# A change to a kernel

A Trainium2 kernel in raw Bass. Each change is traced through the code before it is run; then its result is given, and at the end why.

## The inputs

From the reference program:

~~~python
D_MODEL = 1024
BATCH = 1
SEQ = 128
DEPTH = 2
DEC_BATCH = 1
DEC_SEQ = 256
PAST_LEN = 128
GRID_W = 64
N_Q_HEADS = 8
N_KV_HEADS = 2
GQA_GROUP = N_Q_HEADS // N_KV_HEADS
HEAD_DIM = 64
AXIS_DIM = HEAD_DIM // 2
ATTN_WIDTH = N_Q_HEADS * HEAD_DIM
KV_WIDTH = N_KV_HEADS * HEAD_DIM
ROPE_THETA = 10000.0
Q_BLOCK = 128
HGRN_HEADS = 4
HGRN_K = 128
HGRN_V = 128
HGRN_WIDTH = HGRN_HEADS * HGRN_K
HGRN_CHUNK = 64
N_EXPERTS = 16
N_GROUPS = 4
EXPERTS_PER_GROUP = N_EXPERTS // N_GROUPS
TOP_K = 2
D_FF = 512
EPS = 1e-6
IN_WIDTHS = (ATTN_WIDTH, KV_WIDTH, KV_WIDTH, HGRN_WIDTH, HGRN_WIDTH, HGRN_WIDTH, HGRN_WIDTH, HGRN_WIDTH, D_MODEL, D_MODEL)
IN_COLS = ATTN_WIDTH + 2 * KV_WIDTH + 5 * HGRN_WIDTH + 2 * D_MODEL
kernel_name = 'hybrid_gqa_hgrn2_moe_diffusion_step'
F32 = jnp.float32
_drawn_inputs = setup_inputs
def setup_inputs(seed: int = 0) -> dict:
    key = jax.random.key(seed)
    ks = jax.random.split(key, 32)
    def nrm(k, shape, scale=1.0):
        return jax.random.normal(k, shape, F32) * scale
    return {
        'x_prompt': nrm(ks[0], (BATCH, SEQ, D_MODEL)),
        'x_sample': nrm(ks[1], (DEC_BATCH, DEC_SEQ, D_MODEL)),
        'cache_k': nrm(ks[2], (DEC_BATCH, DEPTH, N_KV_HEADS, PAST_LEN, HEAD_DIM)),
        'cache_v': nrm(ks[3], (DEC_BATCH, DEPTH, N_KV_HEADS, PAST_LEN, HEAD_DIM)),
        'state_fwd': nrm(ks[4], (DEC_BATCH, DEPTH, HGRN_HEADS, HGRN_K, HGRN_V), 0.5),
        'state_bwd': nrm(ks[5], (DEC_BATCH, DEPTH, HGRN_HEADS, HGRN_K, HGRN_V), 0.5),
        'c': nrm(ks[6], (DEC_BATCH, D_MODEL)),
        'c_ctx': nrm(ks[7], (D_MODEL,)),
        'norm1_w': 1.0 + nrm(ks[8], (DEPTH, D_MODEL), 0.02),
        'norm2_w': 1.0 + nrm(ks[9], (DEPTH, D_MODEL), 0.02),
        'w_mod': nrm(ks[10], (DEPTH, D_MODEL, 6 * D_MODEL), 0.5 * D_MODEL ** -0.5),
        'b_mod': nrm(ks[11], (DEPTH, 6 * D_MODEL), 0.02),
        'w_in': nrm(ks[12], (DEPTH, D_MODEL, IN_COLS), D_MODEL ** -0.5),
        'q_norm_w': 1.0 + nrm(ks[13], (DEPTH, HEAD_DIM), 0.02),
        'k_norm_w': 1.0 + nrm(ks[14], (DEPTH, HEAD_DIM), 0.02),
        'hgrn_lb_fwd': 1.0 + nrm(ks[15], (DEPTH, HGRN_WIDTH), 0.1),
        'hgrn_lb_bwd': 1.0 + nrm(ks[16], (DEPTH, HGRN_WIDTH), 0.1),
        'hgrn_norm_w': 1.0 + nrm(ks[17], (DEPTH, HGRN_V), 0.02),
        'w_br_attn': nrm(ks[18], (DEPTH, ATTN_WIDTH, D_MODEL), ATTN_WIDTH ** -0.5),
        'w_br_hgrn': nrm(ks[19], (DEPTH, HGRN_WIDTH, D_MODEL), HGRN_WIDTH ** -0.5),
        'w_out': nrm(ks[20], (DEPTH, D_MODEL, D_MODEL), D_MODEL ** -0.5),
        'w_router': nrm(ks[21], (D_MODEL, N_EXPERTS), D_MODEL ** -0.5),
        'b_router': nrm(ks[22], (N_EXPERTS,), 0.01),
        'w_exp_gate': nrm(ks[23], (DEPTH, N_EXPERTS, D_MODEL, D_FF), D_MODEL ** -0.5),
        'w_exp_up': nrm(ks[24], (DEPTH, N_EXPERTS, D_MODEL, D_FF), D_MODEL ** -0.5),
        'w_exp_down': nrm(ks[25], (DEPTH, N_EXPERTS, D_FF, D_MODEL), D_FF ** -0.5),
    }
def setup_inputs(seed=0):
    import zlib
    import numpy as np
    out = dict(_drawn_inputs(seed))
    spreads = {}
    factors = {'cache_k': 3.142,
     'state_fwd': 8.0,
     'state_bwd': 8.0,
     'norm1_w': 2.798,
     'q_norm_w': 8.0,
     'k_norm_w': 2.86,
     'hgrn_norm_w': 4.239}
    for name, (base, spread) in spreads.items():
        noise = np.random.default_rng([zlib.crc32(name.encode()), seed]).standard_normal(out[name].shape)
        drawn = base * np.exp(spread * noise) if base else spread * noise
        out[name] = __import__('jax').numpy.asarray(drawn.astype(out[name].dtype))
    for name, factor in factors.items():
        out[name] = (out[name] * factor).astype(out[name].dtype)
    return out
~~~

## The kernel

This version passes the check below. Parts that the changes do not touch are left out, as marked.

~~~python
from contextlib import ExitStack
import numpy as np
import concourse.bass as bass
from concourse import mybir
F32 = mybir.dt.float32
I32 = mybir.dt.int32
U8 = mybir.dt.uint8
ALU = mybir.AluOpType
ACT = mybir.ActivationFunctionType
AX = mybir.AxisListType
P = 128
D = 1024
KC = D // P
NT = 3
TOK = NT * P
DEPTH = 2
# ... lines 17 to 19 left out
NE, NG, EPG = 16, 4, 4
FF = 512
BLK = 64
EPS = 1e-6
GRID_W = 64
ROPE_THETA = 10000.0
MAX_EXTRA = 12
YROWS = (NE + MAX_EXTRA) * BLK
# ... lines 28 to 34 stand in the diff
MOD_LEV = 8
COL_MODS = [0, 1, 2, 3, 12, 13, 14, 15]
ROW_MODS = [m for m in range(DEPTH * MODS) if m not in COL_MODS]
# ... lines 38 to 46 left out
MIX_UNITS = [mix_units(L) for L in range(DEPTH)]
# ... lines 48 to 86 left out
UNIT_SLOT = [unit_slots(L)[0] for L in range(DEPTH)]
SLOT_LOADS = [[UNIT_SLOT[L].count(s) for s in range(9)] for L in range(DEPTH)]
EXPERT_LOADS = [6] * 3 + [5] * 6
FIRST_EXPERTS = [[4, 5] + sorted(range(MIX_SLOTS), key=lambda s: unit_slots(L)[1][s]) for L in range(DEPTH)]
# ... lines 91 to 94 left out
                                     + [("i", t) for t in range(NT)] + [("g", 0), ("g", 1)])}
NLEV = 7
LEV_STEPS = NLEV + 1
# ... lines 98 to 104 stand in the diff
C_ID, C_TRI, C_ONE, C_IOTA, C_E64, C_OB, C_BEFORE, C_COS, C_SIN, C_SEL = 0, 128, 256, 384, 448, 464, 480, 496, 624, 752
NCONST = 784
def shape_constants():
    c = np.zeros((P, NCONST), np.float32)
# ... lines 109 to 111 left out
    c[:, C_IOTA:C_IOTA + BLK] = np.arange(BLK)
    c[:, C_E64:C_E64 + NE] = BLK * np.arange(NE)
    c[:, C_OB:C_OB + NE] = (NE - 1) * BLK - BLK * np.arange(NE)
# ... lines 115 to 133 left out
def build(nc, a, o):
# ... lines 135 to 137 left out
    y_scr = nc.dram_tensor("y_scr", [YROWS, D], F32, kind="Internal").ap()
    x_scr = nc.dram_tensor("x_scr", [XROWS, D], F32, kind="Internal").ap()
    with ExitStack() as ctx:
        def sb(name, shape, dt=F32):
            return ctx.enter_context(nc.sbuf_tensor(name, shape, dt))
        def sem(name):
            return ctx.enter_context(nc.semaphore(name))
        ring = sb("ring", [P, 6, 4096])
        xs = sb("xs", [P, NT, D])
        rows_nw = sb("rows_nw", [P, (NT + 1) * D])
        hT_gen = sb("hT_gen", [P, KC * TOK + 9240])
        modb = sb("modb", [P, 3, 2, D])
# ... lines 150 to 152 left out
        gen = hT_gen[:, KC * TOK:KC * TOK + 9240]
# ... lines 154 to 176 left out
        wgt = sb("wgt", [P, 2, NT])
        nov = sb("nov", [1, NE], I32)
# ... lines 179 to 181 left out
        iota = const[:, C_IOTA:C_IOTA + BLK]
        S = ring[:, 4:6, :].rearrange("p a b -> p (a b)")
# ... lines 184 to 194 left out
        MB = modb[:, 0:2].rearrange("p a b c -> p (a b c)")
# ... lines 196 to 200 left out
        qh = gen[:, 0:1536]
        kg = [gen[:, 1536:3072], gen[:, 3072:4608]]
        Cflat = [gen[:, 4608:6156], gen[:, 6156:7704]]
        Cs = [c.rearrange("p (s t) -> p s t", s=SEG) for c in Cflat]
        v_rows = gen[:, 7704:9240].rearrange("p (t c) -> p t c", t=NT)
# ... lines 206 to 210 left out
        mergedS = gen[:, 4608:4608 + KC * TOK].rearrange("p (j t) -> p j t", j=KC)
        gs = gen[:, 2560:3328].rearrange("p (b t) -> p b t", b=2)
        wo_tmp = gen[:, 3328:4352].rearrange("p (b c) -> p b c", b=2)
        weights = [ring[:, s, :] for s in range(6)] + [MB, hT_gen[:, 0:4096], rows_nw[:, :]]
        off = [4096 - KC * TOK]
        def g(n):
            off[0] += n
# ... lines 218 to 223 stand in the diff
        gsil, actb = g(256), g(256)
        aT = g(256).rearrange("p (k s) -> p k s", k=4)
        ysb = [g(512) for _ in range(3)]
# ... lines 227 to 229 left out
        posm = g(NT * NE).rearrange("p (t e) -> p t e", t=NT)
        rlog = y_o[:, 0:TOK]
        sc, sel, rank, top, oh0, oh1, selm, pos, t48, idxa = [g(NT * NE) for _ in range(10)]
# ... lines 233 to 240 stand in the diff
        pX = [ctx.enter_context(nc.psum_tensor(f"pX{i}", [P, 512], F32)) for i in range(4)]
        bank = [pG[0][:, :], pG[1][:, :], pS[:, 0, :], pS[:, 1, :]] + [x[:, :] for x in pX]
        landed = [sem(f"landed{s}") for s in range(9)]
# ... lines 244 to 260 left out
        y_scaled = sem("y_scaled")
        mods_in = sem("mods_in")
        gate_in = sem("gate_in")
# ... lines 264 to 331 left out
        e_gather = sem("e_gather")
        e_xT01 = sem("e_xT01")
        x_zero = sem("x_zero")
        x_put = sem("x_put")
        x_got = [sem(f"x_got{b}") for b in range(3)]
# ... lines 337 to 339 left out
        e_xT = sem("e_xT")
        e_gate = sem("e_gate")
        e_up = sem("e_up")
        e_silu = sem("e_silu")
        e_act = sem("e_act")
        e_aTp = sem("e_aTp")
        e_aT = sem("e_aT")
        e_down = sem("e_down")
        e_y = sem("e_y")
        e_ydma = [sem(f"e_ydma{b}") for b in range(3)]
        v_pe = sem("v_pe")
        v_dve = sem("v_dve")
        v_act = sem("v_act")
        v_gate = sem("v_gate")
# ... lines 354 to 359 stand in the diff
        out_done = sem("out_done")
        block = ctx.enter_context(nc.Block())
        def loads_before(L, s):
# ... lines 363 to 367 left out
        def landed_e(L, s, p):
            return 16 * (loads_before(L, s) + SLOT_LOADS[L][s]) + (p + 1) * 16
# ... lines 370 to 393 left out
        def bc(ap, shape, axis):
            return ap.unsqueeze(axis).broadcast_to(shape)
        @block.sync
        def _(sp):
# ... lines 398 to 406 left out
            def unit(L, name):
# ... lines 408 to 423 left out
                sp.dma_start(dst, src).then_inc(landed[s], 16)
            def expert(L, e, s0, part):
# ... lines 426 to 431 left out
                return sp.dma_start(dst, src).then_inc(landed[s0 + part], 16)
            def count_further(e):
                sp.reg_add(ov, ov, sp.value_load(nov[0:1, bass.ds(e, 1)], min_val=0, max_val=5))
            def further_done(e, gate_and_up=False):
                count_further(e)
                sp.wait_ge(v_pe, sp.snap(ov) * 4 + (V0 - 2 if gate_and_up else V0))
            for L in range(DEPTH):
                for n, name in enumerate(MIX_UNITS[L]):
                    if n >= MIX_SLOTS:
                        sp.wait_ge(group, gno(L, last_group(MIX_UNITS[L][held_before(L, n)])) + 1)
                    elif L > 0:
                        if n == 0:
                            sp.wait_ge(e_down, L * NE - 2)
                            further_done(NE - 3)
                        if n == 1:
                            sp.wait_ge(e_down, L * NE)
                            count_further(NE - 2)
                            further_done(NE - 1)
                            sp.wait_ge(yg_in[NT - 1], 32 * L)
                    unit(L, name)
                    if (L, name) == (0, ("ff", 0)):
                        sp.wait_ge(zeroed, 1)
# ... lines 454 to 459 stand in the diff
                        sp.dma_start(x_scr[XROWS - BLK:XROWS, :].rearrange("p (a c) -> p a c", a=4),
                                     bc(zeros[0:BLK, :], [BLK, 4, 256], 1)).then_inc(x_zero, 16)
                for slot in FIRST_EXPERTS[L]:
# ... lines 463 to 465 left out
                    elif slot == MIX_SLOTS:
                        sp.wait_ge(o_T, NT * (L + 1))
                        if L == 0:
                            for s in (*e_ydma[0:2], v_dma):
                                sp.wait_ge(s, Y0)
                            sp.wait_ge(x_zero, X0)
# ... lines 472 to 477 left out
                sp.wait_ge(e_gather, 2 * (L + 1))
                sp.wait_ge(x_put, 16 * 2 * NT * (L + 1))
                if L > 0:
                    sp.wait_ge(y_all, L)
                    sp.wait_ge(e_xTp, NLOAD * L)
                for row, dst, s in ((NE, xrow_o, xo_first), *((e, xrow[e % 3], x_got[e % 3]) for e in (2, 3, 4))):
                    for hf in range(2):
                        sp.dma_start(dst[BLK * hf:BLK * (hf + 1), :],
                                     x_scr[row * BLK:(row + 1) * BLK, 512 * hf:512 * (hf + 1)]).then_inc(s, 16)
                expert(L, 2, 6, 2)
                def behind(p, c):
                    n, e, s0 = p * 3 + c, p * 3 + (c + 3), 3 * (c % 3)
                    sp.wait_ge(e_gate, p * 3 + (L * NE + c + 1))
                    further_done(n, gate_and_up=True)
                    expert(L, e, s0, 0)
                    sp.wait_ge(e_up, p * 3 + (L * NE + c + 1))
                    expert(L, e, s0, 1)
                    sp.wait_ge(e_down, p * 3 + (L * NE + c + 1))
                    sp.wait_ge(v_pe, sp.snap(ov) * 4 + V0)
# ... lines 497 to 501 left out
            sp.wait_ge(x_done, NT * (DEPTH - 1) + 1)
            sp.dma_start(y_prompt[0], xs[:, 0, :]).then_inc(out_done, 16)
            for t in range(1, NT):
                sp.wait_ge(x_done, NT * (DEPTH - 1) + t + 1)
                sp.dma_start(y_sample[0, (t - 1) * P:t * P, :], xs[:, t, :]).then_inc(out_done, 16)
            sp.wait_ge(out_done, 16 * NT)
            sp.wait_ge(st_stored, 16 * 2 * DEPTH)
            sp.wait_ge(kv_stored, 16 * 2 * DEPTH)
        @block.gpsimd
        def _(pool):
            own = [0]
            def link(ins):
                own[0] += 1
                ins.then_inc(pool_own, 1)
                pool.wait_ge(pool_own, own[0])
            def load_norm(L):
                pool.dma_start(nw[:, :], a["norm2_w"][L:L + 1, :].broadcast_to([P, D])).then_inc(nw_in, 16)
            def load_mod(L, v, dst, s):
                for cnd in range(2):
                    src = bc(mod_scr[L, 2 * v:2 * v + 2, cnd, :], [P, 2, 512], 0)
                    pool.dma_start(modb[:, dst, cnd, :].rearrange("p (a n) -> p a n", a=2), src).then_inc(s, 16)
# ... lines 523 to 529 left out
            for L in range(DEPTH):
# ... lines 531 to 604 left out
                for t in range(NT):
                    pool.wait_ge(sg_mul, NT * L + t + 1)
                    s4 = sg[:, t, :].rearrange("p (h v) -> p h v", h=HH)
                    pool.tensor_tensor(s4, s4, bc(hnw[:, L, :], [P, HH, HK], 1), ALU.mult).then_inc(sg_ready, 1)
# ... lines 609 to 612 left out
                load_mod(L, 2, 2, gate_in)
# ... lines 614 to 621 left out
                load_mod(L, 5, 2, gate_in)
                pool.wait_ge(x_zero, X0)
                pool.wait_ge(route_ready, L + 1)
                for t in range(NT):
# ... lines 626 to 633 stand in the diff
                                                bass.IndirectOffsetOnAxis(ap=idx[:, c, t:t + 1], axis=0)
                                                ).then_inc(yg_in[t], 16)
        @block.scalar
        def _(act):
# ... lines 638 to 640 left out
            act.sem_inc(e_silu, 1)
            act.sem_inc(e_y, 1)
# ... lines 643 to 645 left out
            act.activation(prow[0:16, :], prow[0:16, :], ACT.Silu).then_inc(prow_silu, 1)
            act.wait_ge(lb_ready, 1)
            act.activation(lbe[:, 1:3, :], lbe[:, 1:3, :], ACT.Exp).then_inc(lb_ready, 1)
            act.wait_ge(landed[0], 16)
            act.dma_start(xs[:, 0, :], a["x_prompt"][0]).then_inc(x_in, 16)
            act.dma_start(xs[:, 1:3, :], a["x_sample"][0].rearrange("(t p) c -> p t c", p=P)).then_inc(x_in, 16)
# ... lines 652 to 654 left out
            def mod_copy(L, m):
# ... lines 656 to 660 left out
                act.copy(mod_parts(m), ps).then_inc(mod_evac, 1)
            def parts_store(m):
# ... lines 663 to 665 left out
                act.dma_start(part_scr[b].rearrange("q c n -> (q c) n"),
                              modb[0:P:16, 2, 0, 512 * b:512 * (b + 1)]).then_inc(part_out[b], 16)
# ... lines 668 to 698 left out
            def scale_y(L, t):
                act.wait_ge(yg_in[t], 32 * (L + 1))
                y0 = results[:, t, 0, :]
                act.activation(y0, y0, ACT.Identity, scale=wgt[:, 0, t:t + 1]).then_inc(y_scaled, 1)
            def norm1_square(L, t):
                if L == 0:
                    act.wait_ge(x_in, 32)
                else:
                    act.wait_ge(x_done, NT * (L - 1) + t + 1)
# ... lines 708 to 726 left out
            def att(L, k):
# ... lines 728 to 737 left out
                if 1 <= k <= ATT_STEPS:
# ... lines 739 to 742 left out
                    act.copy(PT[:, 1, 0:nk], bank[5][:, 0:nk]).then_inc(at_PTa, 1)
# ... lines 744 to 749 left out
            for L in range(DEPTH):
                if L == 0:
                    for m in range(2):
                        mod_copy(L, m)
                    for t in range(NT):
                        norm1_square(L, t)
                    for m in range(2, MOD_FIRST):
# ... lines 757 to 763 stand in the diff
                for t in range(min(L, 1), NT):
                    norm1_out(L, t)
                for h in range(HH - 1):
# ... lines 767 to 770 left out
                for gk in range(NKV):
                    act.copy(kT[:, gk, :], bank[5 + gk]).then_inc(kT_ready, 1)
# ... lines 773 to 798 left out
                for t in range(NT):
                    ps = sync_group(L, ("i", t))
                    act.copy(v_rows[:, t, :], ps).then_inc(vrow_ready, 1)
# ... lines 802 to 851 left out
                act.activation(sc, bank[3][:, 0:NT * NE], ACT.Sigmoid).then_inc(rt_sc, 1)
                for hf in range(2):
                    act.wait_ge(e_gather, 2 * L + hf + 1)
                    act.copy(xT01[:, :, 4 * hf:4 * hf + 4, :],
                             bank[4 * hf].rearrange("p (k e s) -> p e k s", k=4, e=2)).then_inc(e_xT01, 1)
                act.wait_ge(route_ready, L + 1)
                act.reg_mov(further_l, 0)
                def expert_of(p, c, load=True):
                    n = p * 3 + (L * NE + c)
                    b = c % 3
                    act.wait_ge(e_gate, n + 1)
                    act.wait_ge(e_act, n + 1)
                    act.activation(gsil, bank[2][:, 0:256], ACT.Silu).then_inc(e_silu, 1)
                    act.wait_ge(e_down, n + 1)
                    act.wait_ge(e_ydma[b], p * 32 + ((c // 3 + L * YS[b]) * 32 + YB[b]))
                    act.copy(ysb[b], bank[1]).then_inc(e_y, 1)
                    act.wait_ge(e_y, n + 2)
                    for hf in range(2):
                        act.dma_start(y_scr[bass.ds(p * (3 * BLK) + c * BLK, BLK), 512 * hf:512 * (hf + 1)],
                                      ysb[b][BLK * hf:BLK * (hf + 1), :]).then_inc(e_ydma[b], 16)
                    if load:
                        act.wait_ge(e_xTp, p * 3 + (NLOAD * L + c))
                        for hf in range(2):
# ... lines 875 to 881 stand in the diff
                            act.wait_ge(v_gate, b + 1)
                            act.activation(gsil, bank[6][:, 0:256], ACT.Silu).then_inc(v_act, 1)
                            row = act.snap(further_l, min_val=0, max_val=MAX_EXTRA - 1) * BLK + NE * BLK
                            for hf in range(2):
                                act.dma_start(xrow_o[BLK * hf:BLK * (hf + 1), :],
                                              x_scr[bass.ds(row + BLK, BLK), 512 * hf:512 * (hf + 1)]).then_inc(xo_got, 16)
                            act.wait_ge(v_dve, b * 4 + 5)
                            for hf in range(2):
                                act.dma_start(y_scr[bass.ds(row, BLK), 512 * hf:512 * (hf + 1)],
                                              y_o[BLK * hf:BLK * (hf + 1), :]).then_inc(v_dma, 16)
                            act.reg_add(further, further, 1)
                            act.reg_add(further_l, further_l, 1)
                expert_of(0, 0, False)
# ... lines 895 to 909 stand in the diff
            def link(ins):
                own[0] += 1
                ins.then_inc(dve_own, 1)
                dve.wait_ge(dve_own, own[0])
# ... lines 914 to 918 left out
            dve.sem_inc(e_act, 1)
            dve.sem_inc(v_dve, 1)
            dve.memset(half[:, :], -0.5)
            dve.memset(brow[:, :, :], 0.0)
            dve.memset(zeros, 0.0).then_inc(zeroed, 1)
            dve.wait_ge(prow_T, 1)
            for cnd in range(2):
                ins = dve.tensor_copy(cst[:, :, cnd, :], bc(bank[2][:, 8 * cnd:8 * cnd + 8], [P, KC, 16], 2))
# ... lines 927 to 966 left out
            def mod_rows(m):
# ... lines 968 to 972 left out
                dve.tensor_tensor(r, r, mbias[:, l, m % MODS - MOD_FIRST, :],
                                  ALU.add).then_inc(mod_summed, 1)
# ... lines 975 to 978 left out
            def norm1_mean(L, t):
                dve.wait_ge(sq_done, NT * 2 * L + t + 1)
                dve.tensor_scalar(stat[:, t:t + 1], stat[:, t:t + 1], 1.0 / D, EPS, ALU.mult,
                                  ALU.add).then_inc(ms_done, 1)
            def norm1_rows(L, t):
                dve.wait_ge(rstd_done, 2 * NT * L + t + 1)
                dve.tensor_scalar(hrow[:, t, :], xs[:, t, :], stat[:, t:t + 1], None, ALU.mult).then_inc(h_ready, 1)
            def norm1_out(L, t):
                cnd = min(t, 1)
                dve.wait_ge(hT_made, 2 * NT * 2 * L + 2 * t + 1)
                for k in range(4):
                    ins = dve.tensor_scalar(hT[:, k, t * P:(t + 1) * P],
                                            bank[2 + 2 * t][:, P * k:P * (k + 1)],
# ... lines 992 to 1007 stand in the diff
                                  ALU.add).then_inc(ms_done, 1)
                dve.wait_ge(rstd_done, NT * (2 * L + 1) + t + 1)
                h = hrow[:, t, :].rearrange("p (k c) -> p c k", k=KC)
                x, scale, shift = (v.rearrange("p (c k) -> p c k", k=KC)
                                   for v in (xs[:, t, :], modb[:, 1, min(t, 1), :], modb[:, 0, min(t, 1), :]))
                link(dve.scalar_tensor_tensor(h, x, stat[:, t:t + 1], scale, ALU.mult, ALU.mult))
                dve.tensor_tensor(h, h, shift, ALU.add).then_inc(h_ready, 1)
# ... lines 1015 to 1038 left out
            def lev(L, s):
                lev_mask(L, s - 2)
                if s == 0:
                    dve.wait_ge(C_ready, 2 * (L + 1))
                    dve.tensor_tensor(LR[0][0], kg[0], kg[1], ALU.add).then_inc(lv_W, 1)
# ... lines 1044 to 1076 left out
            for L in range(DEPTH):
                if L == 0:
# ... lines 1079 to 1086 left out
                    norm1_out(L, 0)
                    mod_cols(3)
                    for t in range(1, NT):
# ... lines 1090 to 1110 stand in the diff
                    norm1_out(L, 2)
                for d in range(2):
                    dve.memset(Cs[d][:, :, 0:1], 0.0)
                for n in range(2 * NT):
# ... lines 1115 to 1127 left out
                    dve.tensor_scalar(ms, ms, 1.0 / HD, EPS, ALU.mult, ALU.add).then_inc(qk_ms, 1)
# ... lines 1129 to 1142 left out
                for d, kind in enumerate(("ff", "fb")):
                    for h in range(HH):
                        dve.wait_ge(f_sig, 2 * HH * L + HH * d + h + 1)
                        x = kg[d][:, h * TOK:(h + 1) * TOK]
                        dve.tensor_scalar(x, x, omT[:, L, d, h:h + 1], lbT[:, L, d, h:h + 1], ALU.mult,
                                          ALU.add).then_inc(f_done, 1)
# ... lines 1149 to 1156 left out
                    dve.tensor_scalar(kg[d], kg[d], -1.0, 1.0, ALU.mult, ALU.add).then_inc(C_ready, 1)
# ... lines 1158 to 1236 left out
                def xT_view(dst):
                    return dst.rearrange("p (a c) s -> p c a s", a=2)
                def xT_src(b):
                    return bank[b].rearrange("p (c a s) -> p c a s", c=4, a=2)
# ... lines 1241 to 1252 left out
                def t3(x):
                    return x.rearrange("p (t e) -> p t e", t=NT)
                def ranks(out, x, n):
# ... lines 1256 to 1260 left out
                    before = const[:, C_BEFORE:C_BEFORE + 16]
# ... lines 1262 to 1279 left out
                dve.tensor_tensor(selm, oh0, oh1, ALU.add).then_inc(rt_sel, 1)
# ... lines 1281 to 1293 left out
                link(dve.tensor_tensor(Pm[:, :, :, :], iota.unsqueeze(1).unsqueeze(1).broadcast_to([P, NT, 2, BLK]),
                                       posm[:, :, 0:2].unsqueeze(3).broadcast_to([P, NT, 2, BLK]),
                                       ALU.is_equal))
                dve.sem_inc(e_P, 1)
                link(dve.tensor_scalar(novf, cnt, float(BLK), None, ALU.is_gt))
                for b in range(2, TOK // BLK):
                    link(dve.scalar_tensor_tensor(novf, cnt, float(BLK * b), novf, ALU.is_gt, ALU.add))
                dve.tensor_copy(nov[:, :], novf[0:1, :])
                link(dve.tensor_tensor_scan(ovs, ones[:, 0:NE], novf, 0.0, ALU.mult, ALU.add))
                link(dve.tensor_tensor(ovs, ovs, novf, ALU.subtract))
                link(dve.scalar_tensor_tensor(ob, ovs, float(BLK), const[:, C_OB:C_OB + NE], ALU.mult, ALU.add))
                link(dve.scalar_tensor_tensor(t3(idxa), t3(pos), float(BLK), bc(ob, [P, NT, NE], 1),
                                              ALU.is_ge, ALU.mult))
                link(dve.tensor_tensor(idxa, idxa, pos, ALU.add))
                link(dve.tensor_tensor(t3(idxa), t3(idxa), bc(const[:, C_E64:C_E64 + NE], [P, NT, NE], 1), ALU.add))
                for c, oh in enumerate((oh0, oh1)):
                    link(dve.tensor_tensor(t48, idxa, oh, ALU.mult))
# ... lines 1311 to 1333 stand in the diff
                                              ALU.mult).then_inc(v_dve, 1)
                            dve.wait_ge(v_pe, b * 4 + 6)
                            dve.tensor_copy(aT_dst(aT_o), aT_src(6)).then_inc(v_dve, 1)
                            dve.wait_ge(v_pe, b * 4 + 7)
# ... lines 1338 to 1351 stand in the diff
                return pe.transpose(out, in_, ident[0:n, 0:n])
            def unit_in(L, name):
                s, n = landed_n(L, name)
                pe.wait_ge(landed[s], n)
# ... lines 1356 to 1369 left out
            def mod(L, m):
                w = unit_in(L, ("mod", m))
                ps = start_group(L, ("mod", m))
                if m == 0:
                    pe.wait_ge(layer_in, 16 * DEPTH)
# ... lines 1375 to 1415 left out
            def idle_products(n, b):
                for _ in range(n):
                    pe.matmul(bank[b], ident, const[:, 0:512], start=True, stop=True)
# ... lines 1419 to 1479 left out
            def block64(dst_gate, dst_up, x, wg, wu):
                last = []
                for dst, w in ((dst_gate, wg), (dst_up, wu)):
                    if w is None:
                        continue
                    for k in range(KC):
                        for hf in range(2):
                            ins = pe.matmul(dst[64 * hf:64 * hf + 64, 0:256], x[:, k, :], w[:, k, 256 * hf:256 * (hf + 1)],
                                            start=(k == 0), stop=(k == KC - 1))
                    last.append(ins)
                return last[-1]
# ... lines 1491 to 1496 left out
            def down64(dst, x, w):
                for k in range(4):
                    for hf in range(2):
                        ins = pe.matmul(dst[64 * hf:64 * hf + 64, :], x[:, k, :], w[:, k, 512 * hf:512 * (hf + 1)],
                                        start=(k == 0), stop=(k == 3))
                return ins
            def turn(dst, src, n, c0=0):
                for c in range(c0, n):
                    ins = transpose(dst[:, P * c:P * (c + 1)], src[:, P * c:P * (c + 1)])
                return ins
            further = pe.alloc_register("pe_further")
            pe.reg_mov(further, 0)
            pe.sem_inc(v_pe, V0)
            pe.wait_ge(setup_in, 16 * 6)
            pe.wait_ge(prow_silu, 1)
            transpose(bank[2][:, 0:48], prow[:, :], 48).then_inc(prow_T, 1)
# ... lines 1513 to 1520 stand in the diff
                            idle_products(3 if m == 0 else 2, 7)
                        else:
# ... lines 1523 to 1542 left out
                for t in range(NT):
                    pe.wait_ge(qk_ready, 2 * NT * L + t + 1)
                    turn(bank[2 + t], Q[:, t, :], 4).then_inc(qk_T, 1)
# ... lines 1546 to 1612 left out
                for t in range(NT):
                    pe.wait_ge(o_ready, NT * L + t + 1)
                    turn(bank[3 + t], orow[:, t, :], 4).then_inc(o_T, 1)
# ... lines 1616 to 1649 left out
                for t in range(NT + 1):
                    before = list(range(min(t, NT)))
# ... lines 1652 to 1662 left out
                for hf in range(2):
                    gather01(bank[4 * hf], hf).then_inc(e_gather, 1)
                pe.wait_ge(e_xT01, 2 * (L + 1))
                def expert_of(p, c, turned=True):
                    n = p * 3 + (L * NE + c)
                    b = c % 3
                    s0, nth = 3 * b, p + c // 3
                    wg, wu = (weights[s0 + i].rearrange("p (k n) -> p k n", k=KC) for i in range(2))
                    wd = weights[s0 + 2].rearrange("p (k n) -> p k n", k=4)
                    pe.wait_ge(landed[s0], landed_e(L, s0, nth))
                    pe.wait_ge(e_silu, n + 1)
                    block64(bank[2], None, xT[b], wg, None).then_inc(e_gate, 1)
                    pe.wait_ge(landed[s0 + 1], landed_e(L, s0 + 1, nth))
                    pe.wait_ge(e_act, n + 1)
                    block64(None, bank[3], xT[b], None, wu).then_inc(e_up, 1)
                    if turned:
                        pe.wait_ge(x_got[(b + 1) % 3], p * 32 + 32 * (NLOAD // 3 * L + 1))
                        turn(bank[4], xrow[(b + 1) % 3], 2)
                    pe.wait_ge(e_act, n + 2)
                    turn(bank[5], actb, 2).then_inc(e_aTp, 1)
                    if turned:
                        turn(bank[4], xrow[(b + 1) % 3], 4, 2).then_inc(e_xTp, 1)
                    pe.wait_ge(e_aT, n + 1)
                    pe.wait_ge(landed[s0 + 2], landed_e(L, s0 + 2, nth))
# ... lines 1687 to 1694 stand in the diff
                            pe.wait_ge(xo_got, done * 32 + 1)
# ... lines 1696 to 1714 stand in the diff
_OUTS = [(1, P, D), (1, 2 * P, D), (1, DEPTH, NKV, P, HD), (1, DEPTH, NKV, P, HD),
         (1, DEPTH, HH, HK, HK), (1, DEPTH, HH, HK, HK)]
def kernel(**inputs):
# ... lines 1718 to 1735 left out
~~~

## The check

Each version is built for the chip and then run in the instruction-level simulator with its race detector on. The run must end, and the outputs must be finite and agree with the reference within bounds. A version can fail by a data race, a semaphore race, a deadlock, NaN or inf, wrong values, a read of memory that it has not written, or a refusal by the build. The simulator fills memory that was never written with NaN and refuses most reads of bytes that still belong to an earlier tile.

## Change 1, to the kernel above

~~~diff
--- before.py
+++ after.py
@@ -28,7 +28,8 @@
 XROWS = YROWS + BLK
 FAR = 10000.0
 NLOAD = NE - 1
-YS = [(NE + 2 - b) // 3 for b in range(3)]
+IDLE_TURN = 7
+YS = [(NE + 1 - b) // 3 for b in range(3)]
 MODS = 12
 MOD_FIRST = 4
 MOD_BEHIND = {"hq": 4, "fb": 6}
@@ -98,7 +99,7 @@
 LEV_TILES = LEV_STEPS * NT
 O_BANK = (6, 7, 2)
 SMALL_LOADS = 16 * 13
-X0 = 16 * (XROWS // P + 1)
+X0 = 16 * (XROWS // P + 2)
 Y0 = 16 * (MAX_EXTRA * BLK // P) // 3
 V0 = 3
 YB = [Y0, Y0, 1]
@@ -218,6 +219,7 @@
             assert off[0] <= 9240
             return gen[:, off[0] - n:off[0]]
         Pm = g(NT * 2 * BLK).rearrange("p (t e s) -> p t e s", t=NT, e=2)
+        lastP = g(NT * P).rearrange("p (t n) -> p t n", t=NT)
         xrow = [g(512) for _ in range(3)]
         xT01 = g(2 * KC * BLK).rearrange("p (e k s) -> p e k s", e=2, k=KC)
         xT = [xT01[:, 0], xT01[:, 1], g(KC * BLK).rearrange("p (k s) -> p k s", k=KC)]
@@ -233,8 +235,8 @@
         cmp1, cmp2 = gsil[:, 0:192], actb[:, 0:192]
         gsum, grank, gb = g(12), g(12), g(12)
         cnt, novf, ovs, ob = g(16), g(16), g(16), g(16)
-        idxf, wsum, wrec = g(6), g(NT), g(NT)
-        results = gen[:, 0:2 * NT * D].rearrange("p (t c d) -> p t c d", t=NT, c=2)
+        idxf, wsum, wrec, wlast = g(6), g(NT), g(NT), g(NT)
+        results = S[:, 0:2 * NT * D].rearrange("p (t c d) -> p t c d", t=NT, c=2)
         zeros = S[:, 7936:8192]
         pG = [ctx.enter_context(nc.psum_tensor(f"pG{i}", [P, 512], F32)) for i in range(2)]
         pS = ctx.enter_context(nc.psum_tensor("pS", [P, 2, 512], F32))
@@ -354,6 +356,10 @@
         v_dma = sem("v_dma")
         y_all = sem("y_all")
         yg_in = [sem(f"yg_in{t}") for t in range(NT)]
+        last_onehot = sem("last_onehot")
+        last_turned = sem("last_turned")
+        last_weights = sem("last_weights")
+        last_out = sem("last_out")
         x_done = sem("x_done")
         dve_own = sem("dve_own")
         pool_own = sem("pool_own")
@@ -454,6 +460,8 @@
                         for i, r in enumerate(range(NE * BLK, YROWS, P)):
                             sp.dma_start(y_scr[r:r + P, :].rearrange("p (a c) -> p a c", a=4),
                                          bc(zeros, [P, 4, 256], 1)).then_inc((*e_ydma[0:2], v_dma)[i % 3], 16)
+                        sp.dma_start(y_scr[(NE - 1) * BLK:NE * BLK, :].rearrange("p (a c) -> p a c", a=4),
+                                     bc(zeros[0:BLK, :], [BLK, 4, 256], 1)).then_inc(x_zero, 16)
                         for r in range(0, XROWS - BLK, P):
                             sp.dma_start(x_scr[r:r + P, :].rearrange("p (a c) -> p a c", a=4),
                                          bc(zeros, [P, 4, 256], 1)).then_inc(x_zero, 16)
@@ -626,8 +634,8 @@
                     for c in range(2):
                         pool.indirect_dma_start(x_scr[:, :], bass.IndirectOffsetOnAxis(ap=idx[:, c, t:t + 1], axis=0),
                                                 hrow[:, t, :], None).then_inc(x_put, 16)
-                pool.wait_ge(e_xT, NLOAD * (L + 1))
                 pool.wait_ge(y_all, L + 1)
+                pool.wait_ge(landed[1], landed_e(L, 1, NE // 3))
                 for t in range(NT):
                     for c in range(2):
                         pool.indirect_dma_start(results[:, t, c, :], None, y_scr[:, :],
@@ -757,7 +765,6 @@
                         mod_copy(L, m)
                 else:
                     norm1_square(L, 0)
-                    scale_y(L - 1, 2)
                     norm1_out(L, 0)
                     norm1_square(L, 1)
                     norm1_square(L, 2)
@@ -875,7 +882,9 @@
                             act.dma_start(xrow[(b + 1) % 3][BLK * hf:BLK * (hf + 1), :],
                                           x_scr[bass.ds(p * (3 * BLK) + (c + 4) * BLK, BLK),
                                                 512 * hf:512 * (hf + 1)]).then_inc(x_got[(b + 1) % 3], 16)
-                    more = act.value_load(nov[0:1, bass.ds(p * 3 + c, 1)], min_val=0, max_val=5)
+                    further_blocks(p * 3 + c)
+                def further_blocks(e):
+                    more = act.value_load(nov[0:1, bass.ds(e, 1)], min_val=0, max_val=5)
                     with act.If(more > 0):
                         with act.Fori(0, more):
                             b = act.snap(further)
@@ -895,15 +904,23 @@
                 with act.Fori(0, 4) as p:
                     for c in range(1, 4):
                         expert_of(p, c)
-                for c in range(1, 4):
+                for c in range(1, 3):
                     expert_of(4, c, False)
+                further_blocks(NE - 1)
                 for j in range(3):
                     act.wait_ge(e_ydma[j], 32 * YS[j] * (L + 1) + YB[j])
                 act.wait_ge(v_dma, act.snap(further) * 32 + Y0)
                 act.wait_ge(xo_got, act.snap(further) * 32 + 1)
                 act.sem_inc(y_all, 1)
-                for t in range(2 if L + 1 < DEPTH else NT):
-                    scale_y(L, t)
+                n = L * NE + NE - 1
+                act.wait_ge(e_gate, n + 1)
+                act.wait_ge(e_act, n + 1)
+                act.activation(gsil, bank[2][:, 0:256], ACT.Silu).then_inc(e_silu, 1)
+                scale_y(L, 0)
+                scale_y(L, 1)
+                act.wait_ge(e_down, n + 1)
+                act.copy(ysb[0], bank[1]).then_inc(e_y, 1)
+                scale_y(L, 2)
         @block.vector
         def _(dve):
             own = [0]
@@ -992,16 +1009,38 @@
                                             modT[:, L, 1, k, cnd:cnd + 1], modT[:, L, 0, k, cnd:cnd + 1],
                                             ALU.mult, ALU.add)
                 ins.then_inc(hT_v, 1)
-            def combine(L, t, part):
+            def pair(L, t):
                 y0, y1 = results[:, t, 0, :], results[:, t, 1, :]
-                if part == 0:
-                    dve.wait_ge(yg_in[t], 32 * (L + 1))
-                    dve.wait_ge(y_scaled, NT * L + t + 1)
-                    link(dve.scalar_tensor_tensor(y0, y1, wgt[:, 1, t:t + 1], y0, ALU.mult, ALU.add))
-                elif part == 1:
-                    link(dve.tensor_tensor(y0, y0, modb[:, 2, min(t, 1), :], ALU.mult))
-                else:
-                    dve.tensor_tensor(xs[:, t, :], xs[:, t, :], y0, ALU.add).then_inc(x_done, 1)
+                dve.wait_ge(yg_in[t], 32 * (L + 1))
+                dve.wait_ge(y_scaled, NT * L + t + 1)
+                link(dve.scalar_tensor_tensor(y0, y1, wgt[:, 1, t:t + 1], y0, ALU.mult, ALU.add))
+            def gated(t):
+                y0 = results[:, t, 0, :]
+                link(dve.tensor_tensor(y0, y0, modb[:, 2, min(t, 1), :], ALU.mult))
+            def into_x(t, y):
+                return dve.tensor_tensor(xs[:, t, :], xs[:, t, :], y, ALU.add)
+            def last_gated(L, t):
+                y1 = results[:, t, 1, :]
+                dve.wait_ge(last_out, NT * L + t + 1)
+                for hf in range(2):
+                    ins = dve.tensor_tensor(y1[:, 512 * hf:512 * (hf + 1)], bank[2 + 2 * t + hf],
+                                            modb[:, 2, min(t, 1), 512 * hf:512 * (hf + 1)], ALU.mult)
+                link(ins)
+            def last_added(L, t):
+                y0 = results[:, t, 0, :]
+                dve.wait_ge(last_out, NT * L + t + 1)
+                for hf in range(2):
+                    ins = dve.tensor_tensor(y0[:, 512 * hf:512 * (hf + 1)], bank[2 + 2 * t + hf],
+                                            y0[:, 512 * hf:512 * (hf + 1)], ALU.add)
+                link(ins)
+            def combine_first(L):
+                dve.wait_ge(gate_in, 16 * 4 * (L + 1))
+                pair(L, 0)
+                gated(0)
+                link(into_x(0, results[:, 0, 0, :]))
+                pair(L, 1)
+                last_gated(L, 0)
+                into_x(0, results[:, 0, 1, :]).then_inc(x_done, 1)
             def norm2(L, t):
                 dve.wait_ge(sq_done, NT * (2 * L + 1) + t + 1)
                 dve.tensor_scalar(stat[:, t:t + 1], stat[:, t:t + 1], 1.0 / D, EPS, ALU.mult,
@@ -1090,21 +1129,20 @@
                         norm1_out(L, t)
                     dve.wait_ge(small_in, SMALL_LOADS)
                 else:
-                    dve.wait_ge(gate_in, 16 * 4 * L)
-                    for part in range(3):
-                        combine(L - 1, 0, part)
-                    combine(L - 1, 1, 0)
+                    combine_first(L - 1)
+                    last_added(L - 1, 1)
                     norm1_mean(L, 0)
-                    combine(L - 1, 1, 1)
+                    gated(1)
                     norm1_rows(L, 0)
-                    combine(L - 1, 1, 2)
+                    into_x(1, results[:, 1, 0, :]).then_inc(x_done, 1)
                     dve.wait_ge(mc_evac, MOD_FIRST * (L + 1))
                     norm1_out(L, 0)
-                    combine(L - 1, 2, 0)
-                    combine(L - 1, 2, 1)
+                    pair(L - 1, 2)
+                    last_added(L - 1, 2)
                     norm1_mean(L, 1)
-                    combine(L - 1, 2, 2)
+                    gated(2)
                     norm1_rows(L, 1)
+                    into_x(2, results[:, 2, 0, :]).then_inc(x_done, 1)
                     norm1_mean(L, 2)
                     norm1_out(L, 1)
                     norm1_rows(L, 2)
@@ -1311,23 +1349,26 @@
                     link(dve.tensor_reduce(idxf[:, NT * c:NT * (c + 1)], t3(t48), AX.X, ALU.add))
                 dve.tensor_copy(idx[:, :, :].rearrange("p c t -> p (c t)"), idxf).then_inc(route_ready, 1)
                 dve.wait_ge(route_ready, L + 1)
-                def expert_of(p, c, turned=True):
-                    n = p * 3 + (L * NE + c)
+                def activated(n):
                     dve.wait_ge(e_up, n + 1)
                     dve.wait_ge(e_silu, n + 2)
                     dve.tensor_tensor(by_pairs(actb), pairs(bank[3][:, 0:256]), pairs(gsil),
                                       ALU.mult).then_inc(e_act, 1)
                     dve.wait_ge(e_aTp, n + 1)
                     dve.tensor_copy(aT_dst(aT), aT_src(5)).then_inc(e_aT, 1)
+                def expert_of(p, c, turned=True):
+                    activated(p * 3 + (L * NE + c))
                     if turned:
                         dve.wait_ge(e_xTp, p * 3 + (NLOAD * L + c))
                         dve.tensor_copy(xT_view(xT[(c + 1) % 3]), xT_src(4)).then_inc(e_xT, 1)
-                    more = dve.value_load(nov[0:1, bass.ds(p * 3 + c, 1)], min_val=0, max_val=5)
+                    further_blocks(p * 3 + c, xT[c % 3])
+                def further_blocks(e, x):
+                    more = dve.value_load(nov[0:1, bass.ds(e, 1)], min_val=0, max_val=5)
                     with dve.If(more > 0):
                         with dve.Fori(0, more):
                             b = dve.snap(further)
                             dve.wait_ge(v_pe, b * 4 + 4)
-                            dve.tensor_copy(xT_view(xT[c % 3]), xT_src(7)).then_inc(v_dve, 1)
+                            dve.tensor_copy(xT_view(x), xT_src(7)).then_inc(v_dve, 1)
                             dve.wait_ge(v_pe, b * 4 + 5)
                             dve.wait_ge(v_act, b + 1)
                             dve.tensor_tensor(by_pairs(actb), pairs(bank[7][:, 0:256]), pairs(gsil),
@@ -1338,14 +1379,31 @@
                             dve.wait_ge(v_dma, b * 32 + Y0)
                             dve.tensor_copy(y_o, bank[7]).then_inc(v_dve, 1)
                             dve.reg_add(further, further, 1)
+                e = NE - 1
+                link(dve.tensor_tensor(wlast.unsqueeze(2), t3(sc)[:, :, e:e + 1], t3(selm)[:, :, e:e + 1], ALU.mult))
+                link(dve.tensor_tensor(wlast, wlast, wrec, ALU.mult))
+                dve.wait_ge(e_gather, 2 * (L + 1))
+                link(dve.tensor_tensor(Pm[:, :, :, :], iota.unsqueeze(1).unsqueeze(1).broadcast_to([P, NT, 2, BLK]),
+                                       posm[:, :, e:e + 1].unsqueeze(3).broadcast_to([P, NT, 2, BLK]), ALU.is_equal))
+                P3 = Pm.rearrange("p t e s -> p t (e s)")
+                dve.tensor_tensor(P3, P3, bc(wlast, [P, NT, 2 * BLK], 2), ALU.mult).then_inc(last_onehot, 1)
                 expert_of(0, 0, False)
-                with dve.Fori(0, 5) as p:
+                dve.wait_ge(last_turned, L + 1)
+                dve.tensor_copy(lastP, bank[0][:, 0:NT * P].rearrange("p (t n) -> p t n", t=NT)).then_inc(last_weights, 1)
+                with dve.Fori(0, 4) as p:
                     for c in range(1, 4):
                         expert_of(p, c)
-            dve.wait_ge(gate_in, 16 * 4 * DEPTH)
-            for t in range(NT):
-                for part in range(3):
-                    combine(DEPTH - 1, t, part)
+                for c in range(1, 3):
+                    expert_of(4, c)
+                further_blocks(NE - 1, xT[1])
+                activated(L * NE + NE - 1)
+            combine_first(DEPTH - 1)
+            for t in range(1, NT):
+                if t > 1:
+                    pair(DEPTH - 1, t)
+                last_added(DEPTH - 1, t)
+                gated(t)
+                into_x(t, results[:, t, 0, :]).then_inc(x_done, 1)
         @block.tensor
         def _(pe):
             def transpose(out, in_, n=P):
@@ -1513,8 +1571,7 @@
             pe.wait_ge(cst_ready, 1)
             for L in range(DEPTH):
                 if L > 0:
-                    pe.wait_ge(e_y, NE * L + 1)
-                    idle_products(21, 2)
+                    idle_products(IDLE_TURN, 0)
                 else:
                     for m in range(MOD_FIRST):
                         if m < MOD_FIRST - 1:
@@ -1687,8 +1744,17 @@
                     pe.wait_ge(e_y, n + 1)
                     down64(bank[1], aT, wd).then_inc(e_down, 1)
                     pe.wait_ge(route_ready, L + 1)
-                    more = pe.value_load(nov[0:1, bass.ds(p * 3 + c, 1)], min_val=0, max_val=5)
+                    further_blocks(p * 3 + c, c, nth, xT[b])
+                    if turned:
+                        pe.wait_ge(e_xT, p * 3 + (NLOAD * L + c))
+                def further_blocks(e, c, nth, x):
+                    s0 = 3 * (c % 3)
+                    wg, wu = (weights[s0 + i].rearrange("p (k n) -> p k n", k=KC) for i in range(2))
+                    wd = weights[s0 + 2].rearrange("p (k n) -> p k n", k=4)
+                    more = pe.value_load(nov[0:1, bass.ds(e, 1)], min_val=0, max_val=5)
                     with pe.If(more > 0):
+                        for i in range(3):
+                            pe.wait_ge(landed[s0 + i], landed_e(L, s0 + i, nth))
                         with pe.Fori(0, more):
                             done = pe.snap(further)
                             pe.wait_ge(xo_first, 32 * (L + 1))
@@ -1696,19 +1762,48 @@
                             pe.wait_ge(v_dve, done * 4 + 1)
                             turn(bank[7], xrow_o, 4).then_inc(v_pe, 1)
                             pe.wait_ge(v_dve, done * 4 + 2)
-                            block64(bank[6], None, xT[b], wg, None).then_inc(v_gate, 1)
-                            block64(None, bank[7], xT[b], None, wu).then_inc(v_pe, 1)
+                            block64(bank[6], None, x, wg, None).then_inc(v_gate, 1)
+                            block64(None, bank[7], x, None, wu).then_inc(v_pe, 1)
                             pe.wait_ge(v_dve, done * 4 + 3)
                             turn(bank[6], actb, 2).then_inc(v_pe, 1)
                             pe.wait_ge(v_dve, done * 4 + 4)
                             down64(bank[7], aT_o, wd).then_inc(v_pe, 1)
                             pe.reg_add(further, further, 1)
-                    if turned:
-                        pe.wait_ge(e_xT, p * 3 + (NLOAD * L + c))
+                def last_expert():
+                    n = L * NE + NE - 1
+                    wg, wu = (weights[i].rearrange("p (k n) -> p k n", k=KC) for i in range(2))
+                    wd = weights[2].rearrange("p (k n) -> p k n", k=4)
+                    further_blocks(NE - 1, 0, NE // 3, xT[1])
+                    pe.wait_ge(landed[0], landed_e(L, 0, NE // 3))
+                    pe.wait_ge(e_silu, n + 1)
+                    block64(bank[2], None, xT[0], wg, None).then_inc(e_gate, 1)
+                    pe.wait_ge(landed[1], landed_e(L, 1, NE // 3))
+                    pe.wait_ge(e_act, n + 1)
+                    block64(None, bank[3], xT[0], None, wu).then_inc(e_up, 1)
+                    pe.wait_ge(e_act, n + 2)
+                    turn(bank[5], actb, 2).then_inc(e_aTp, 1)
+                    pe.wait_ge(e_aT, n + 1)
+                    pe.wait_ge(landed[2], landed_e(L, 2, NE // 3))
+                    pe.wait_ge(e_y, n + 1)
+                    down64(bank[1], aT, wd).then_inc(e_down, 1)
+                    pe.wait_ge(last_weights, L + 1)
+                    pe.wait_ge(e_y, n + 2)
+                    for t in range(NT):
+                        for u in range(2):
+                            ins = pe.matmul(bank[2 + 2 * t + u], lastP[64 * u:64 * u + 64, t, :],
+                                            ysb[0][64 * u:64 * u + 64, :], start=True, stop=True)
+                        ins.then_inc(last_out, 1)
                 expert_of(0, 0, False)
-                with pe.Fori(0, 5) as p:
+                pe.wait_ge(last_onehot, L + 1)
+                for t in range(NT):
+                    ins = transpose(bank[0][:, P * t:P * (t + 1)], Pm[:, t, :, :].rearrange("p e s -> p (e s)"))
+                ins.then_inc(last_turned, 1)
+                with pe.Fori(0, 4) as p:
                     for c in range(1, 4):
                         expert_of(p, c)
+                for c in range(1, 3):
+                    expert_of(4, c)
+                last_expert()
 _INS = ["x_prompt", "x_sample", "cache_k", "cache_v", "state_fwd", "state_bwd", "c", "c_ctx", "norm1_w", "norm2_w",
         "w_mod", "b_mod", "w_in", "q_norm_w", "k_norm_w", "hgrn_lb_fwd", "hgrn_lb_bwd", "hgrn_norm_w", "w_br_attn",
         "w_br_hgrn", "w_out", "w_router", "b_router", "w_exp_gate", "w_exp_up", "w_exp_down"]
~~~

### Trace

1. The diff, in order.
 - Constants: `IDLE_TURN = 7`. `YS` becomes `(NE + 1 - b) // 3`. `X0` gains one DMA. `NLOAD = NE - 1` stays as context.
 - Buffers: `lastP` (384 floats) and `wlast` (3) join gen. `results` moves from gen to `S` (ring slots 4 and 5).
 - Semaphores: `last_onehot`, `last_turned`, `last_weights`, `last_out`.
 - SP: one more zero store, into `y_scr` rows 960..1023, counted on `x_zero`.
 - Pool: the wait on `e_xT` goes and one on `landed[1]` comes.
 - Act: `further_blocks` is split out; expert 15 gets its own tail without stores; `scale_y` moves.
 - DVE: `combine` is replaced; the weighted one-hot for expert 15 is added; the loops end at expert 14.
 - PE: idle products move to bank 0 and the `e_y` wait goes; `last_expert` is added; the loops end at expert 14.

2. Zero stores. XROWS = 28*64 + 64 = 1856. `range(0, 1792, 128)` gives 14 DMAs, the tail one more, and the new one makes 16. X0 = 16*(14+2) = 256, which agrees. Pool does `pool.wait_ge(x_zero, X0)` before its gathers, so the `y_scr` zeros are in place. SP waits X0 under `slot == MIX_SLOTS`, and that branch also guards the source `zeros` before a weight overwrites it, if MIX_SLOTS is 4. The line that sets it is left out.

3. Stores of y. Experts 0..14 store: b=0 has 0,3,6,9,12, b=1 has five, b=2 has five. YS is 17//3, 16//3, 15//3 = 5,5,5. Act's closing waits are 32*5*(L+1)+YB, which match. Expert 15's `act.copy(ysb[0], bank[1])` has no wait of its own on `e_ydma[0]`, but the loop before `y_all` has already waited for the full count.

4. Can the gather overwrite live weights in slots 4 and 5? Expert 13 (p=4, c=1) has s0=3 and is the last user. Pool waits `y_all`, which follows 13's stored y and `v_dma` for all further blocks, those of 15 included. PE's reads are therefore over. Expert 15 sits in slots 0, 1, 2. Which lines write `S` early in the next layer is left out.

5. Values. The one-hot for e=15 uses `posm`, so it presumably matches only positions below 64; those rows gather zeros and the product supplies them. Positions from 64 up use further rows of `y_scr`, as before. Pm is rewritten after `dve.wait_ge(e_gather, 2 * (L + 1))`, when PE has finished reading it. The transpose puts rows e*64+s on partitions, so `lastP[64*u...]` and `ysb[0][64*u...]` share their start partition, and each half goes to its own bank. The making of `wgt` is left out.

6. Banks for the last products. Bank 0 was evacuated under `e_xT01`, filled by the three transposes, and read by DVE before `last_weights`, which PE awaits. Banks 2 and 3: PE waited `e_act` n+2, which implies `e_silu` n+2. Bank 5: `e_aT` n+1. Bank 1: `e_y` n+2. Bank 4: the `e_xT` wait of expert 14. Banks 6 and 7: DVE's further copies precede its `e_aT` increment in its queue. The removed `e_y` wait at the layer top was NE*L+1; the last expert of the layer before waits (L-1)*NE+15+2, the same number.

7. Layer 0's tail for a cycle. `e_y` starts at 1 and gets 15 copies, so PE's n+1 = 16 is met before the down product. Act issues the silu before `scale_y`, so gathers do not hold back DVE's `activated` and the down product behind it. Pool needs `y_all` and slot 1's sixth expert load, neither of which depends on expert 15's result. `e_y` then reaches 17 and `last_out` reaches 3. Layer 0 ends.

8. Turn counts. PE increments `e_xTp` only where `turned`: `expert_of(0, 0, False)` gives 0. `pe.Fori(0, 4)` with c=1..3 gives 12. `for c in range(1, 3): expert_of(4, c)` gives 2. `last_expert` has no turn into bank 4. The total per layer is 14. Before the change `pe.Fori(0, 5)` gave 15, equal to NLOAD = 15, the last turn serving only to consume the row-16 load.

9. Is the per-layer base of the waits adjusted? NLOAD is still NE - 1 = 15. Layer 0 is fine: at p=4, c=2 the value is 12+0+2 = 14, the fourteenth turn. Layer 1: SP executes, under `if L > 0`, `sp.wait_ge(e_xTp, NLOAD * L)`, which asks for 15. The count after layer 0 is 14. The next increment is expert 1's turn in layer 1.

10. Can that increment arrive first? PE's turn in expert 1 waits `x_got[2]` at 32*(5*1+1) = 192. Layer 0 supplied 5 loads to each buffer: rows 2..4 from SP and rows 5..16 from Act, 15 in all, so `x_got[2]` stands at 160. The missing 32 come from SP's loads of rows 2, 3, 4, which stand behind the blocked wait. SP waits for PE and PE waits for SP.

11. Could a hidden increment supply the missing one? An extra increment of `e_xTp` in setup or per layer would have let DVE's `p*3 + (NLOAD*L + c)` pass before its transpose in the earlier kernel, reading bank 4 too soon. The old counts close exactly at 15. The printed PE code increments it only in the `turned` branch. Even past SP, DVE at layer 1, c=1 would ask for 16 with 15 available, and PE's `e_xT` wait would be short in the same way. The old Pool wait for `NLOAD * (L + 1)` was removed, while these base values were not changed.

12. Space. gen starts at 1024. Printed items: Pm 384, lastP 384, xrow 1536, xT01 and xT 1536, gsil/actb 512, aT 256, ysb 1536, posm 48, ten of 48 = 480, 36, 64, 15. The sum is 7811. The three left-out lines must hold `xrow_o`, `y_o`, `aT_o`, about 1280, for 9091 of 9240. The assert would hold.

13. Weighing. The race possibilities in layer 0 close on printed waits; an overlap with early `S` writers in layer 1 cannot be seen. The count mismatch in step 9 is independent of schedule and data: SP needs 15 from a semaphore that stands at 14 until SP itself proceeds. The forecast is a hang in layer 1's expert section.

Verdict before the run: it deadlocks (chance of passing: 4 in 100).

### Result

The version deadlocked.

~~~text
DeadlockException: Deadlock detected!
simulate(): machine quiescent with 10 timeline(s) still parked — deadlock:
  Core 0: PE waits for SP, SP waits for PE.
  The program has branches, so an instruction said to be still to come may never run.
  Core 0: PE is stuck at I-9366 (Matmult, kernel.py:1410): x_got2 (Sem206) is 160 and must be >= 192. SP I-447 (DMACopy, kernel.py:493) would add 16, but comes 2 instructions after I-445, where SP is stuck; 3 more instructions would add to it.
  Core 0: SP is stuck at I-445 (DMACopy, kernel.py:493): e_xTp (Sem209) is 14 and must be >= 15. PE I-9374 (Matmult, kernel.py:1410) would add 1, but comes 6 instructions after I-9366, where PE is stuck; 4 more instructions would add to it.
  Core 0: PL is stuck at I-1022 (EventSemaphore, just before kernel.py:641): y_all (Sem227) is 1 and must be >= 2. ACT I-3020 (EventSemaphore, just before kernel.py:918) would add 1, but comes 179 instructions after I-10405, where ACT is stuck.
  Core 0: ACT is stuck at I-10405 (FusedRegOps, just before kernel.py:874): e_down (Sem217) is 17 and must be >= 18. PE I-9385 (Matmult, kernel.py:1558) would add 1, but comes 15 instructions after I-9366, where PE is stuck; 5 more instructions would add to it.
  Core 0: DVE is stuck at I-5111 (TensorCopy, kernel.py:1358): e_aTp (Sem215) is 17 and must be >= 18. PE 
~~~

## Trying a fix

Steps 9 and 10 hold: SP's `e_xTp` wait (14, needs 15) blocks the loads behind PE's `x_got2` wait (160, needs 192). This repair takes base 14 for turns but five loads per buffer, so `NLOAD` splits; the row-16 load, now unturned, gets its own wait before `y_all`.

~~~diff
--- before.py
+++ after.py
@@ -28,5 +28,5 @@
 XROWS = YROWS + BLK
 FAR = 10000.0
-NLOAD = NE - 1
+NLOAD = NE - 2
 IDLE_TURN = 7
 YS = [(NE + 1 - b) // 3 for b in range(3)]
@@ -912,4 +912,5 @@
                 act.wait_ge(v_dma, act.snap(further) * 32 + Y0)
                 act.wait_ge(xo_got, act.snap(further) * 32 + 1)
+                act.wait_ge(x_got[1], 32 * (NE // 3) * (L + 1))
                 act.sem_inc(y_all, 1)
                 n = L * NE + NE - 1
@@ -1734,5 +1735,5 @@
                     block64(None, bank[3], xT[b], None, wu).then_inc(e_up, 1)
                     if turned:
-                        pe.wait_ge(x_got[(b + 1) % 3], p * 32 + 32 * (NLOAD // 3 * L + 1))
+                        pe.wait_ge(x_got[(b + 1) % 3], p * 32 + 32 * (NE // 3 * L + 1))
                         turn(bank[4], xrow[(b + 1) % 3], 2)
                     pe.wait_ge(e_act, n + 2)
~~~

SP's wait becomes 14, which layer 0 supplies, and all printed `e_xTp` and `e_xT` bases follow. PE still asks `x_got[2]` for 192, now reachable. Act's new wait asks 160 per layer, exactly five loads already issued, and SP's next loads follow `y_all`. The remaining risk is a left-out use of `NLOAD` or a fault later in layer 1 that the hang hid; passing is more likely than not. Chance of passing: 80 in 100.

The patched version passed the check.

The pass confirms that a base of 14 breaks the cycle and that the five loads per buffer agree with `NE // 3`; the patched version was not run on a chip. It cures the fault and keeps the change. The wait on `x_got[1]` was not tested alone. It is for a row-16 load into `xrow[1]` that no turn reads any more, so `y_all` now depends on it. That load, in Act's `expert_of`, could go, but `x_got[1]` would then count four loads a layer and need a base of its own in PE's wait.

## Why change 1 failed

A wait above every increment that can precede it never ends; the rule comes from the code and the message. Before the change the turn made in expert 15 kept turns and loads equal, so one constant could serve both. A chip would hang too: the Trainium skill's page on debugging hangs names unsatisfiable semaphore waits as a cause.

The trace in hindsight. The forecast was right, with the right cause; steps 8 to 10 decided it. Step 10 has one false attribution: "The missing 32 come from SP's loads of rows 2, 3, 4". By `x_got[e % 3]` only row 2 feeds `x_got[2]`, in two halves of 16; rows 3 and 4 feed `x_got[0]` and `x_got[1]`. The cycle is unaffected.

Step 11's doubt about a hidden increment is settled by the count in the message. Step 12 took about 1280 floats for left-out lines; the version was built, so the assert held. Steps 2, 4 and 5 also leaned on unprinted lines (`MIX_SLOTS`, early users of `S`, the making of `wgt`). The hang left the rest of layer 1 untested; the patched version ran through it and passed.

To carry over. When a change alters how often a semaphore is incremented in a layer, as by peeling an iteration out of a loop, recount the increments per layer and compare them with every wait whose base is a constant times the layer number. Do the same for each buffer's load counter, because layer 0, where the base is multiplied by zero, cannot show this error.
